# A change to a kernel

A Trainium2 kernel in Tile. Each change is traced through the code before it is run; then its result is given, and at the end why.

## The inputs

From the reference program:

~~~python
D_MODEL = 1024
BATCH = 1
SEQ = 512
DEPTH = 1
D_MIX = 2 * D_MODEL
D_CONV = D_MIX // 2
D_LRU = D_MIX - D_CONV
CONV_GROUPS = 8
LRU_HEADS = 8
LRU_HEAD_DIM = D_LRU // LRU_HEADS
CONV_KERNEL = 31
SHORT_CONV = 4
LRU_C = 8.0
D_IN = 3 * D_CONV + 2 * D_LRU
EPS = 1e-6
N_META = 16
GRID_W = 64
Q_BLOCK = 128
ROPE_THETA = 10000.0
MLA_HEADS = 4
Q_LORA = 256
KV_LORA = 128
NOPE_DIM = 128
ROPE_DIM = 64
V_DIM = 128
QK_DIM = NOPE_DIM + ROPE_DIM
GQA_HEADS = 4
GQA_KV_HEADS = 2
GQA_DIM = 128
AXIAL_HALF = GQA_DIM // 2
MLA_WIDTH = MLA_HEADS * V_DIM
GQA_WIDTH = GQA_HEADS * GQA_DIM
MIX_WIDTH = MLA_WIDTH + GQA_WIDTH
IN_SPLITS = (Q_LORA, KV_LORA, ROPE_DIM, GQA_HEADS * GQA_DIM, GQA_KV_HEADS * GQA_DIM, GQA_KV_HEADS * GQA_DIM)
IN_COLS = sum(IN_SPLITS)
IN_OFFSETS = tuple(int(o) for o in np.cumsum(IN_SPLITS)[:-1])
N_EXPERTS = 32
TOP_K = 4
D_FF = D_MODEL
SWIGLU_LIMIT = 7.0
SWIGLU_ALPHA = 1.702
RMS_EPS = 1e-6
LN_EPS = 1e-5
DEEPNORM_ALPHA = (2.0 * DEPTH) ** 0.25
def setup_inputs(seed=0):
    out = dict(first_inputs(seed))
    for name, value in second_inputs(seed + 1).items():
        if name != "x":
            out[name + "_2"] = value
    return out
def setup_inputs(seed=0):
    import zlib
    import numpy as np
    out = dict(_drawn_inputs(seed))
    spreads = {}
    factors = {'dw_b': 4.444,
     'cln_b': 6.888,
     'pw2_b': 3.803,
     'br': 8.0,
     'bi': 4.67,
     'g_q_a_2': 4.67,
     'g_q_gqa_2': 5.606,
     'g_k_gqa_2': 5.089,
     'b_router_2': 3.538,
     'b_gate_up_2': 8.0,
     'b_down_2': 6.41,
     'ln2_b_2': 2.853}
    for name, (base, spread) in spreads.items():
        noise = np.random.default_rng([zlib.crc32(name.encode()), seed]).standard_normal(out[name].shape)
        drawn = base * np.exp(spread * noise) if base else spread * noise
        out[name] = __import__('jax').numpy.asarray(drawn.astype(out[name].dtype))
    for name, factor in factors.items():
        out[name] = (out[name] * factor).astype(out[name].dtype)
    return out
~~~

## The kernel

This version passes the check below. Parts that the changes do not touch are left out, as marked.

~~~python
from contextlib import ExitStack
import numpy as np
import concourse.bass as bass
import concourse.tile as tile
from concourse import mybir
from concourse._compat import with_exitstack
F32 = mybir.dt.float32
F32R = mybir.dt.float32r
BF16 = mybir.dt.bfloat16
I32 = mybir.dt.int32
AF = mybir.ActivationFunctionType
OP = mybir.AluOpType
PSUM = bass.MemoryType.PSUM
DRAM = bass.MemoryType.DRAM
D = 1024
S = 512
NM = 16
NK = S + NM
HK = NK // 2
NE = 32
EPS = 1e-6
# ... lines 22 to 32 stand in the diff
    pos = np.concatenate([np.arange(NM, NK), np.arange(NM)]).astype(f)
    t = np.arange(S)
    row = np.concatenate([t // 64, np.full(NM, -1)]).astype(f)
    col = np.concatenate([t % 64, np.arange(NM)]).astype(f)
    def block(p):
        ang = (p[None, :] * inv[:, None]).astype(f)
        c, s = np.cos(ang).astype(f), np.sin(ang).astype(f)
        return np.concatenate([c, c]), np.concatenate([-s, s])
    cm, sm = block(pos)
    cr, sr = block(row)
    cc, sc = block(col)
# ... lines 44 to 57 left out
class Weights:
    def __init__(self, nc, pools, slots):
        self.nc, self.slots = nc, list(slots)
        self.parts = [(pools, f"wpart{i}") for i in range(2)]
        self.todo, self.raw, self.part = [], [], []
    def add(self, *loads, split=True, n=2048):
        self.todo.append((loads, split, n))
    def issue(self):
        if not self.todo:
            return
        loads, split, n = self.todo.pop(0)
        pool, tag = slot = self.slots.pop(0)
        t = pool.tile([128, 2048], F32, tag=tag, name="wraw", bufs=1)
        for view, src in loads:
            self.nc.sync.dma_start(out=view(t), in_=src)
        self.raw.append((t, split, n, slot))
# ... lines 74 to 76 left out
    def split(self):
        t, s, n, slot = self.raw.pop(0)
        if not s:
            self.part.append((t, slot))
            return
        self.slots.append(slot)
        pool, tag = slot = self.parts.pop(0)
        self.parts.append(slot)
# ... lines 85 to 87 left out
        self.nc.vector.tensor_tensor(out=lo[:, :n], in0=t[:, :n], in1=hi[:, :n].bitcast(F32), op=OP.subtract)
        self.part.append((hi, lo))
        self.issue()
    def release(self, slot):
        self.slots.append(slot)
        self.issue()
    def ahead(self, n):
        while len(self.part) < n and self.raw:
            self.split()
    def get(self, ahead=1):
        self.ahead(1 + ahead)
        return self.part.pop(0)
@with_exitstack
def block_kernel(ctx, tc, A, out, dbg=None, upto=99):
# ... lines 102 to 107 left out
    const = ctx.enter_context(tc.tile_pool(name="const", bufs=1))
    ps = ctx.enter_context(tc.tile_pool(name="ps", bufs=1, space=PSUM))
    dram = ctx.enter_context(tc.tile_pool(name="dram", bufs=1, space=DRAM))
    wp = ctx.enter_context(tc.tile_pool(name="wp", bufs=3))
    msch = ctx.enter_context(ExitStack())
    msch.enter_context(tc.manual_schedule())
    def psa(name="pa", shape=(128, 512)):
        return ps.tile(list(shape), F32, tag="a", name=name, bufs=4)
    def pss(name="pss"):
        return ps.tile([128, 2, 512], F32, tag="s", name=name, bufs=2)
# ... lines 118 to 122 left out
    def split(pl, src, shape, tag, bufs=None, hi_engine=None):
        hi = pl.tile(shape, F32R, tag=tag + "h", name=tag + "h", bufs=bufs)
        lo = pl.tile(shape, F32R, tag=tag + "l", name=tag + "l", bufs=bufs)
        split_to(hi, lo, src)
        return hi, lo
    def split_to(hi, lo, src):
        act.copy(out=hi, in_=src)
        dve.tensor_tensor(out=lo, in0=src, in1=hi.bitcast(F32), op=OP.subtract)
    def bcast(v, pl, tag, bufs=None):
        t = pl.tile([128, D], F32, tag=tag, name=tag, bufs=bufs)
        pool.dma_start(out=t, in_=bass.AP(tensor=v.tensor, offset=v.offset, ap=[[0, 128], [1, D]]))
        return t
    RAW, RAWX = 2, 6
    W = Weights(nc, wp, [(wp, f"wraw{i}") for i in range(RAW)])
    def flat(t):
        return t
    def k8(t, n=256):
        return t[:, :8 * n].rearrange("p (k n) -> p k n", k=8)
    def kn(k, n):
        return lambda t: t[:, :k * n].rearrange("p (k n) -> p k n", k=k)
    mod_w, w_in, w_out = A["mod_w"][0], A["w_in"][0], A["w_out"][0]
    def add_cols(w, c0, n=256):
        W.add((kn(8, n), w[:, c0:c0 + n].rearrange("(k p) n -> p k n", p=128)), n=8 * n)
    for c in range(8):
        W.add(*[(lambda t, q_=q_: k8(t)[:, :, 128 * q_:128 * q_ + 128],
                 w_in[:, 1024 * q_ + 128 * c:1024 * q_ + 128 * c + 128].rearrange("(k p) n -> p k n", p=128))
# ... lines 149 to 164 stand in the diff
    def cols_of(w, c0, n):
        return w[:, c0:c0 + n].rearrange("(k p) n -> p k n", p=128)
    W.add((lambda t: k8(t)[:, :, 0:192], cols_of(w_in2, 256, 192)),
          (lambda t: k8(t)[:, :, 192:256], cols_of(w_in2, 384, 64)))
    add_cols(w_in2, 960)
    add_cols(w_in2, 0)
    add_cols(w_in2, 448)
    add_cols(w_in2, 704)
    add_cols(w_in2, 1216)
    qb4 = w_qb.rearrange("(k p) (h n) -> k p h n", p=128, h=4)
    W.add(*[(lambda t, k=k: t[:, 768 * k:768 * k + 512].rearrange("p (h n) -> p h n", h=4), qb4[k][:, :, 0:128])
# ... lines 176 to 178 left out
    W.add((kn(1, 1024), w_kvb.rearrange("(k p) n -> p k n", p=128)), n=1024)
    b_gu, b_dn = A["b_gate_up_2"][0], A["b_down_2"][0]
    for src, n in ((b_gu, 2 * D), (b_dn, D)):
        W.add(*[(lambda t, q_=q_, n=n: t[32 * q_:32 * q_ + 32, 0:n], src) for q_ in range(2)], split=False)
    for hf in range(2):
        for g in range(2):
            W.add((kn(4, 512), w_o[512 * g:512 * g + 512, 512 * hf:512 * hf + 512]
                   .rearrange("(k p) n -> p k n", p=128)))
    w_gu, w_dn = A["w_gate_up_2"][0], A["w_down_2"][0]
    NI = NE + NXS
    G, DN = [(0, q_) for q_ in range(4)] + [(1, q_) for q_ in range(4)], [(2, q_) for q_ in range(4)]
# ... lines 190 to 192 left out
    def add_pass(n, of):
        for e, g, q_ in passes(n):
            gu, dn = of(e)
            w = dn if g == 2 else gu[:, 1024 * g:1024 * g + 1024]
            W.add((kn(2, 1024), w[256 * q_:256 * q_ + 256, :].rearrange("(k p) n -> p k n", p=128)))
# ... lines 198 to 200 left out
    pB = st.enter_context(tc.tile_pool(name="pB", bufs=1))
    px = pX.enter_context(tc.tile_pool(name="px", bufs=1))
    R = px.tile([128, 4, 128], F32, name="R")
    pool.memset(R, 0.0)
    x_in = A["x"][0]
    xt = [px.tile([128, D], F32, name=f"x{i}") for i in range(4)]
    for i in range(4):
        sp.dma_start(out=xt[i], in_=x_in[128 * i:128 * i + 128, :])
    mod_u = []
    for k in range(8):
# ... lines 211 to 234 stand in the diff
    dve.memset(eps[:, 1:2], LN_EPS)
    ones = const.tile([128, 128], F32, name="ones")
    dve.memset(ones, 1.0)
    inv1k = const.tile([128, 128], F32, name="inv1k")
    dve.memset(inv1k, 1.0 / D)
    nT = px.tile([128, 8, S], F32, name="nT")
    ss = const.tile([128, 64], F32, name="ss")
    for i in range(4):
        junk = px.tile([128, D], F32, tag="junk", name="junk", bufs=2)
# ... lines 244 to 251 stand in the diff
        pe.transpose(pt[:, 0:128], R[:, i, :], ident)
        act.copy(out=C[:, i, :], in_=pt[:, 0:128])
    def col(c0, n=1, t=0):
# ... lines 255 to 295 stand in the diff
    pX.close()
    pA = stA.enter_context(tc.tile_pool(name="pA", bufs=1))
    z, t_, q, po, tm = V[:, 5], V[:, 6], V[:, 7], V[:, 8], V[:, 9]
    dve.tensor_scalar(out=tm, in0=lam, scalar1=-1.0, scalar2=None, op0=OP.mult)
    dve.tensor_tensor(out=z, in0=lam, in1=tm, op=OP.min)
    act.activation(out=z, in_=z, func=AF.Exp)
    dve.tensor_scalar(out=po, in0=z, scalar1=2.0, scalar2=None, op0=OP.add)
    dve.reciprocal(out=po, in_=po)
    dve.tensor_tensor(out=t_, in0=z, in1=po, op=OP.mult)
    dve.tensor_tensor(out=q, in0=t_, in1=t_, op=OP.mult)
# ... lines 306 to 312 left out
    dve.tensor_scalar(out=cvec, in0=tm, scalar1=-LRU_C, scalar2=None, op0=OP.mult)
    dve.tensor_scalar(out=ncvec, in0=tm, scalar1=LRU_C, scalar2=None, op0=OP.mult)
    bg = []
    def drain(n):
        for _ in range(min(n, len(bg))):
            bg.pop(0)()
    def proj(o, w, m, xs, nk, n):
        (wh, wl) = w
        wv = [t[:, :nk * n].rearrange("p (k n) -> p k n", k=nk) for t in (wh, wl)]
        for k in range(nk):
            mm3(o, [t[:, k, 128 * m:128 * m + 128] for t in wv], [t[:, k, :] for t in xs], k == 0, k == nk - 1)
    acc = pA.tile([128, 8, S], F32, tag="acc", name="acc")
    scs = pA.tile([128, 8, S], F32, tag="scs", name="scs")
    r8 = pA.tile([128, 8, S], F32, tag="r8", name="r8")
    ylru = pA.tile([128, 8, S], F32, tag="ylru", name="ylru")
    VV = 13
    def vv(name):
# ... lines 330 to 349 stand in the diff
        proj(pcv, w, 0, (hh, hl), 8, 256)
        proj(pcg, w, 1, (hh, hl), 8, 256)
        sg = pA.tile([128, S], F32, tag="sg", name="sg", bufs=2)
# ... lines 353 to 362 stand in the diff
    lxb = pA.tile([128, 2, S + 4], F32, tag="lx", name="lx")
    def lru_in(p):
        wx = W.get(1)
        for m in range(2):
            c = 2 * p + m
# ... lines 368 to 374 stand in the diff
            drain(DR_LX)
            for j in range(3):
                dve.scalar_tensor_tensor(out=xs, in0=lx[:, j:j + S], scalar=sc_w[:, 8 * j + c:8 * j + c + 1], in1=xs,
# ... lines 378 to 385 stand in the diff
            mm3(pi, [t[:, 256 + 128 * (c % 2):384 + 128 * (c % 2)] for t in wri], xsp[c], True, True)
            ix = ixs[c] = vv("ixs")[:, 0:S]
            act.activation(out=r8[:, c, :], in_=pr, func=AF.Sigmoid, bias=br[:, c:c + 1])
# ... lines 389 to 397 stand in the diff
            act.activation(out=dst[:, c, :], in_=p_, func=AF.Silu)
# ... lines 399 to 460 stand in the diff
            c = 2 * i + m
            pp = psa("pp")
# ... lines 463 to 478 stand in the diff
    vec = pA.tile([128, 4, D], F32, tag="r8", name="vec")
    gb, fin, leg, leb = [vec[:, i, :] for i in range(4)]
    for t, v in ((gb, A["mod_b"][0, 2048:3072]), (fin, A["final_g"]), (leg, A["ln_emb_g_2"]), (leb, A["ln_emb_b_2"])):
        pool.dma_start(out=t, in_=bass.AP(tensor=v.tensor, offset=v.offset, ap=[[0, 128], [1, D]]))
    for hf in range(2):
        pg = pss("pg")[:, 0, :]
        pe.matmul(pg, ones, gacc[:, 512 * hf:512 * hf + 512], start=True, stop=True)
        dve.scalar_tensor_tensor(out=gb[:, 512 * hf:512 * hf + 512], in0=pg, scalar=1.0,
                                 in1=gb[:, 512 * hf:512 * hf + 512], op0=OP.add, op1=OP.add)
    pO = pA
    x2 = pB.tile([128, 4, D], F32, tag="hl", name="x2")
    pool.dma_start(out=x2, in_=x_in.rearrange("(i p) d -> p i d", p=128))
    yb = pA.tile([128, 4, 2, S], F32R, tag="scs", name="yb")
    def ln_stats(pl, src, n, dst, e):
        bs = pl.tile([128, 2, 6], F32, tag="bs", name="bs", bufs=2)
        for q_ in range(2):
            dve.bn_stats(out=bs[:n, q_, :], in_=src[:, 512 * q_:512 * q_ + 512])
        mv = pl.tile([128, 2], F32, tag="mv", name="mv", bufs=2)
        dve.bn_aggr(out=mv[:n], in_=bs[:n])
        act.activation(out=dst[:, 0:1], in_=mv[:n, 1:2], func=AF.Sqrt, bias=eps[:n, e:e + 1])
        dve.reciprocal(out=dst[:, 0:1], in_=dst[:, 0:1])
        dve.scalar_tensor_tensor(out=dst[:, 1:2], in0=mv[:n, 0:1], scalar=-1.0, in1=dst[:, 0:1],
# ... lines 501 to 504 left out
    hm = pB.tile([NM, D], F32, tag="hm", name="hm")
    pool.dma_start(out=hm, in_=A["meta_tokens_2"])
    ln_stats(pO, hm, NM, ss[0:NM, 16:18], 1)
    dve.tensor_scalar(out=hm, in0=hm, scalar1=ss[0:NM, 16:17], scalar2=ss[0:NM, 17:18], op0=OP.mult, op1=OP.add)
    affine(hm, NM, leg, leb)
    acc8 = [psa("po0"), psa("po1"), psa("po2"), psa("po3")]
    s2 = [pss("po4"), pss("po5")]
    po = [s2[0], s2[1], acc8[0:2], acc8[2:4]]
    def po_(i, hf):
        return po[i][:, hf, :] if i < 2 else po[i][hf]
    def yparts(u):
        ys = []
        for n in (2 * u, 2 * u + 1):
            src = yc[:, n, :] if n < 8 else ylru[:, n - 8, :]
            ys.append([yb[:, n % 4, 0, :], yb[:, n % 4, 1, :]])
            split_to(*ys[-1], src)
        return ys
    def out_mm(u, w, ys, i):
        for kk in range(2):
            for hf in range(2):
                mm3(po_(i, hf), [t[:, 128 * i:128 * i + 128] for t in ys[kk]],
                    [t[:, 1024 * kk + 512 * hf:1024 * kk + 512 * hf + 512] for t in w], u == 0 and kk == 0,
                    u == 7 and kk == 1)
    ys = yparts(0)
    for u in range(6):
        w = W.get(1)
# ... lines 531 to 534 left out
    w6, w7 = W.get(1), W.get(0)
    y7 = yparts(7)
    h = pB.tile([128, 4, D], F32, tag="hh", name="h")
    h_d = dram.tile([S, D], F32, name="h_d")
    def emb(i):
        hi_ = h[:, i, :]
        for hf in range(2):
            sl_ = slice(512 * hf, 512 * hf + 512)
            dve.tensor_tensor(out=h[:, i, sl_], in0=po_(i, hf), in1=gb[:, sl_], op=OP.mult)
        dve.tensor_tensor(out=hi_, in0=hi_, in1=x2[:, i, :], op=OP.add)
        junk = pA.tile([128, D], F32, tag="lx", name="junk2")
        act.activation(out=junk, in_=hi_, func=AF.Square, accum_out=ss[:, 20 + i:21 + i])
        act.activation(out=ss[:, 24 + i:25 + i], in_=ss[:, 20 + i:21 + i], func=AF.Sqrt, scale=1.0 / D, bias=eps[:, 0:1])
        dve.reciprocal(out=ss[:, 28 + i:29 + i], in_=ss[:, 24 + i:25 + i])
        dve.scalar_tensor_tensor(out=hi_, in0=hi_, scalar=ss[:, 28 + i:29 + i], in1=fin, op0=OP.mult, op1=OP.mult)
        dump(f"x1_{i}", hi_)
        st_ = ss[:, 32 + 2 * i:34 + 2 * i]
        ln_stats(pO, hi_, 128, st_, 1)
        act.activation(out=hi_, in_=hi_, func=AF.Identity, scale=st_[:, 0:1], bias=st_[:, 1:2])
# ... lines 554 to 565 left out
    scr = pB.tile([128, 8, S], F32, tag="hl", name="scr").rearrange("p a b -> p (a b)")
    rope = scr[:, 0:4 * NK].rearrange("p (t n) -> p t n", t=4)
    pool.dma_start(out=rope, in_=A["t_rope"])
# ... lines 569 to 573 left out
    for i in range(4):
        pt = pss("pth")
        for k in range(8):
            pe.transpose(pt[:, k // 4, 128 * (k % 4):128 * (k % 4) + 128], h[:, i, 128 * k:128 * k + 128], ident)
        src = pt.rearrange("p a (k n) -> p (a k) n", k=4)
        split_to(hT[0][:, :, 128 * i:128 * i + 128], hT[1][:, :, 128 * i:128 * i + 128], src)
    pt = psa("pthm")
    for k in range(8):
        pe.transpose(pt[:, 16 * k:16 * k + 16], hm[:, 128 * k:128 * k + 128], ident[0:NM, 0:NM])
    split_to(hT[0][:, :, S:], hT[1][:, :, S:], pt[:, 0:128].rearrange("p (k n) -> p k n", k=8))
    scr2 = pB.tile([128, 8, S], F32, tag="hh", name="scr2").rearrange("p a b -> p (a b)")
# ... lines 585 to 592 left out
    def zproj(w, n, cols, meta):
        wv = [t[:, :8 * n].rearrange("p (k n) -> p k n", k=8) for t in w]
        if meta:
            o = pss("pz")
            for q_ in range(2):
                for k in range(8):
                    mm3(o[:, q_, 0:HK], [cols(t[:, k, :]) for t in wv],
                        [t[:, k, HK * q_:HK * q_ + HK] for t in hT], k == 0, k == 7)
            return wide(o)
        o = psa("pz")
# ... lines 603 to 605 left out
    def cslice(c0):
        return lambda t: t[:, c0:c0 + 128]
    stat = const.tile([128, 2, 40], F32, name="stat")
    pool.memset(stat, 1.0)
    def colsum(pst, n0, sq, ntile):
        for i in range(ntile):
            m = 128 if i < 4 else NM
            pe.matmul(pst[0:m, 8 * i + n0:8 * i + n0 + 1], sq[:, 128 * i:128 * i + m], ones[:, 0:1],
                      start=True, stop=True)
    def swapped(parts, n):
        if n == S:
            o = psa("psw")
# ... lines 618 to 620 left out
        o = pss("psw")
        for q_ in range(2):
            sl_ = slice(HK * q_, HK * q_ + HK)
            pe.matmul(o[:, q_, 0:HK], permr, parts[0][:, sl_], start=True, stop=False)
            pe.matmul(o[:, q_, 0:HK], permr, parts[1][:, sl_], start=False, stop=True)
# ... lines 626 to 634 left out
    def normed(zc, n0, pst, n):
        o = pss("pbc")
        of = []
        for i in range(5):
            m = 128 if i < 4 else NM
            f0 = 128 * i
            while f0 < 128 * i + m:
                f1 = min(128 * i + m, HK if f0 < HK else NK)
                q_ = f0 // HK
                pe.matmul(o[:, q_, f0 - HK * q_:f1 - HK * q_],
                          stat[0:m, 1, 8 * i + n0:8 * i + n0 + 1].to_broadcast([m, 128]),
                          ident[0:m, f0 - 128 * i:f1 - 128 * i], start=True, stop=True)
                f0 = f1
        dve.tensor_tensor(out=w2(zc[:, 0:NK]), in0=w2(zc[:, 0:NK]), in1=wide(o), op=OP.mult)
    def stat_rsqrt(pst, c0, c1, ntile):
        for lo_, hi_, m in ((0, 4, 128), (4, 5, NM)):
            if lo_ >= ntile:
                continue
            src = pst[0:m, 8 * lo_:8 * hi_].rearrange("p (i c) -> p i c", c=8)[:, :, c0:c1]
            d0 = stat[0:m, 0, 8 * lo_:8 * hi_].rearrange("p (i c) -> p i c", c=8)[:, :, c0:c1]
            d1 = stat[0:m, 1, 8 * lo_:8 * hi_].rearrange("p (i c) -> p i c", c=8)[:, :, c0:c1]
            act.activation(out=d0, in_=src, func=AF.Sqrt, bias=eps[0:m, 0:1])
            dve.reciprocal(out=d1, in_=d0)
    def square(src, n, scale):
        t = tmp()
        act.activation(out=shp(t, n), in_=src, func=AF.Square, scale=scale)
        return t
    R128 = 128.0 ** -0.5
    pst = psa("pst")
    w = W.get(1)
    pk = zproj(w, 256, cslice(0), True)
    kvz = keep(0)
    act.activation(out=w2(kvz), in_=pk, func=AF.Copy, scale=g_kv_a)
# ... lines 668 to 671 left out
    w = W.get(1)
    kg = []
    for g in range(2):
        pk = zproj(w, 256, cslice(128 * g), True)
        t = keep(2 + g)
        act.activation(out=w2(t), in_=pk, func=AF.Copy, scale=g_k_g)
        colsum(pst, 1 + g, square(pk, NK, R128), 5)
        kg.append(t)
    stat_rsqrt(pst, 0, 3, 5)
    kr = split(p1, kpe, [128, NK], "kr")
    rotate(kpe, kr, NK, 0)
    split_to(kr[0], kr[1], kpe)
    normed(kvz, 0, None, NK)
    kvn = split(p1, kvz, [128, NK], "kvn")
    kgp = []
    for g in range(2):
        kp = split(pG, kg[g], [128, NK], f"kgp{g}")
        rotate(kg[g], kp, NK, 1)
        normed(kg[g], 1 + g, None, NK)
        split_to(kp[0], kp[1], kg[g])
        kgp.append(kp)
    pst = psa("pst2")
    w = W.get(1)
    qa = []
    for m in range(2):
        pq = zproj(w, 256, cslice(128 * m), False)
        t = tmp()
        act.activation(out=t[:, 0:S], in_=pq, func=AF.Copy, scale=g_q_a[:, m:m + 1])
        colsum(pst, m, square(pq, S, 1.0 / 16), 4)
        qa.append(split(p1, t[:, 0:S], [128, S], f"qa{m}"))
    qgp = []
    for u in range(2):
        w = W.get(1)
        for m in range(2):
# ... lines 706 to 708 left out
            act.activation(out=t, in_=pq, func=AF.Copy, scale=g_q_g)
            colsum(pst, 2 + hd, square(pq, S, R128), 4)
            qp = split(pG, t, [128, S], f"qg{hd}")
            rotate(t, qp, S, 1)
            split_to(qp[0], qp[1], t)
            qgp.append(qp)
# ... lines 715 to 720 left out
    act.activation(out=qst[:, :, 0:5], in_=qst[:, :, 0:5], func=AF.Sqrt, bias=eps[:, 0:1])
# ... lines 722 to 726 left out
    w = W.get(1)
    vg = [pG.tile([128, 5, 256], F32R, tag=t, name=t) for t in ("vgh", "vgl")]
    for i in range(5):
        m = 128 if i < 4 else NM
        pv = psa("pvg")
# ... lines 732 to 734 left out
        split_to(vg[0][0:m, i, :], vg[1][0:m, i, :], pv[0:m, 0:256])
    stH.close()
    wq = W.get(1)
    wqv = [t[:, 0:1536].rearrange("p (k n) -> p k n", k=2) for t in wq]
    qr = []
    for pair in range(2):
        pq = psa("pqr")
# ... lines 742 to 745 left out
        t2 = tmp()
        act.copy(out=t[:, 0:S], in_=pq)
        qp = split(p1, t[:, 0:S], [128, S], f"qr{pair}")
        sw = swapped(qp, S)
        dve.tensor_tensor(out=t2[:, 0:S], in0=sw, in1=rope[:, 1, 0:S], op=OP.mult)
        dve.tensor_tensor(out=t[:, 0:S], in0=t[:, 0:S], in1=rope[:, 0, 0:S], op=OP.mult)
        dve.tensor_tensor(out=t[:, 0:S], in0=t[:, 0:S], in1=t2[:, 0:S], op=OP.add)
        split_to(qp[0], qp[1], t[:, 0:S])
        qr.append(qp)
    pP = st1.enter_context(tc.tile_pool(name="pP", bufs=1, side="right"))
    o = pB.tile([128, 8, S], F32, tag="hl", name="o")
    pso = psa("pso")
    P = {}
    def scores(hd, parts, sc):
        for i in range(4):
            s_ = pss("psc")
            for q_ in range(2):
                kk = slice(HK * q_, HK * q_ + HK)
                for n, (qp, kp, p0_, p1_) in enumerate(parts):
                    mm3(s_[:, q_, 0:HK], [t[p0_:p1_, 128 * i:128 * i + 128] for t in qp],
# ... lines 766 to 770 left out
            act.activation(out=w2(pp), in_=wide(s_), func=AF.Exp, scale=qst[:, i, sc:sc + 1], bias=mx[:, 1:2],
# ... lines 772 to 775 left out
    def values(hd, v, c0):
        po_ = psa("pov")
        for kt in range(5):
            m = 128 if kt < 4 else NM
            pt = psa("ptp")
            for i in range(4):
                pe.transpose(pt[0:m, 128 * i:128 * i + 128], P[hd, i][:, 128 * kt:128 * kt + m], ident)
            th = pP.tile([128, S], F32R, tag="PTh", name="PTh", bufs=3)
            tl = pP.tile([128, S], F32R, tag="PTl", name="PTl", bufs=3)
            split_to(th[0:m], tl[0:m], pt[0:m])
            mm3(po_, [t[0:m, kt, c0:c0 + 128] for t in v], [th[0:m], tl[0:m]], kt == 0, kt == 4)
        sq = pP.tile([128, S], F32, tag="osq", name="osq", bufs=1)
        act.activation(out=sq, in_=po_, func=AF.Square, scale=512.0 ** -0.5)
        dve.tensor_scalar(out=o[:, hd, :], in0=po_, scalar1=g_o[:, hd:hd + 1], scalar2=None, op0=OP.mult)
        for i in range(4):
            pe.matmul(pso[:, 8 * i + hd:8 * i + hd + 1], sq[:, 128 * i:128 * i + 128], ones[:, 0:1],
# ... lines 792 to 796 left out
    pM = st1.enter_context(tc.tile_pool(name="pM", bufs=1))
    wkv = [t[:, 0:1024] for t in W.get(0)]
    vm = [pM.tile([128, 5, S], F32R, tag=t, name=t) for t in ("vmh", "vml")]
    for i in range(5):
        m = 128 if i < 4 else NM
        pv = psa("pvm")
        mm3(pv[0:m], [t[:, 128 * i:128 * i + m] for t in kvn],
            [t.rearrange("p (h n) -> p h n", h=4)[:, :, 128:256] for t in wkv], True, True)
        split_to(vm[0][0:m, i, :], vm[1][0:m, i, :], pv[0:m])
    for hd in range(4):
        pq = psa("pqn")
        for k in range(2):
            mm3(pq, [t[:, k, 128 * hd:128 * hd + 128] for t in wqv], qa[k], k == 0, k == 1)
        qn = split(pM, pq, [128, S], "qn", bufs=2)
        pk = pss("pkn")
        for q_ in range(2):
            mm3(pk[:, q_, 0:HK], [t[:, 256 * hd:256 * hd + 128] for t in wkv],
                [t[:, HK * q_:HK * q_ + HK] for t in kvn], True, True)
        kn_ = [pM.tile([128, NK], F32R, tag=t, name=t, bufs=2) for t in ("knh", "knl")]
        act.copy(out=w2(kn_[0]), in_=wide(pk))
        dve.tensor_tensor(out=w2(kn_[1]), in0=wide(pk), in1=w2(kn_[0]).bitcast(F32), op=OP.subtract)
# ... lines 818 to 825 left out
    act.activation(out=rst, in_=rst, func=AF.Sqrt, bias=eps[:, 0:1])
    dve.reciprocal(out=rst, in_=rst)
    st1.close()
    h1_d = dram.tile([S, D], F32, name="h1_d")
    acc_d = dram.tile([S, D], F32, name="acc_d")
# ... lines 831 to 833 left out
    l1g = bcast(A["ln1_g_2"], pC, "l1g")
    l1b = bcast(A["ln1_b_2"], pC, "l1b")
    rw = pC.tile([128, 8, NE], F32, tag="rw", name="rw")
    pool.dma_start(out=rw, in_=A["w_router_2"][0].rearrange("(k p) e -> p k e", p=128))
    rb = pC.tile([128, NE], F32, tag="rb", name="rb")
    v_ = A["b_router_2"]
    pool.dma_start(out=rb, in_=bass.AP(tensor=v_.tensor, offset=v_.offset, ap=[[0, 128], [1, NE]]))
    hr = pB.tile([128, 4, D], F32, tag="hh", name="hr")
    pool.dma_start(out=hr, in_=h_d.rearrange("(i p) d -> p i d", p=128))
    bgu = pK.tile([64, 2 * D], F32R, tag="bgu", name="bgu")
    bdn = pK.tile([64, D], F32R, tag="bdn", name="bdn")
    for dst, n in ((bgu, 2 * D), (bdn, D)):
        bt, slot = W.get(0)
# ... lines 847 to 871 left out
    def norm1(i):
        hi_ = hr[:, i, :]
        st_ = ss[:, 40 + 2 * i:42 + 2 * i]
# ... lines 875 to 889 left out
        h2 = pB.tile([128, D], F32, tag="hm", name="h2")
        act.activation(out=h2, in_=hi_, func=AF.Copy, scale=ALPHA)
        pool.dma_start(out=acc_d[128 * i:128 * i + 128, :], in_=h2)
    for hf in range(2):
        sl_ = slice(512 * hf, 512 * hf + 512)
# ... lines 895 to 1014 left out
    pM = stM.enter_context(tc.tile_pool(name="pM2", bufs=1))
# ... lines 1016 to 1032 left out
    def swiglu(pg, ac):
        v2 = pg.rearrange("p a (n two) -> p a n two", two=2)
        sg = pM.tile([128, 2, 256], F32, tag="sg", name="sg", bufs=2)
# ... lines 1036 to 1092 left out
            it["at"] = [pM.tile([128, 8, 128], F32R, tag=t, name=t) for t in ("ath", "atl")]
# ... lines 1094 to 1112 left out
    before = {0: [], 1: [(at_parts, -1, 2), (at_parts, -1, 3)], 2: [(place, 2)], 4: [(finish, -1), (gather, 2)],
              5: [(xparts, 1)], 6: [(glu, 0, 0)], 9: [(at_parts, 0, 0), (at_parts, 0, 1)], 10: [(glu, 0, 1)]}
# ... lines 1115 to 1125 left out
    for n in range(NI + 1):
# ... lines 1127 to 1137 left out
        for p, (e, g, q_) in zip(where, passes(n)):
# ... lines 1139 to 1141 left out
            if q_ == 0:
                bias = bgu[:, 1024 * g:1024 * g + 1024] if g < 2 else bdn
                acc = pss("pg")
# ... lines 1145 to 1147 left out
            acc, src = it["acc"][g], it["xp"] if g < 2 else it["at"]
            for k in range(2):
                sh, sl_ = [t[:, 2 * q_ + k, :] for t in src]
# ... lines 1151 to 1215 left out
    for i in range(4):
        st_ = ss[:, 48 + 2 * i:50 + 2 * i]
# ... lines 1218 to 1243 left out
~~~

## The check

Each version is built for the chip and then run in the instruction-level simulator with its race detector on. The run must end, and the outputs must be finite and agree with the reference within bounds. A version can fail by a data race, a semaphore race, a deadlock, NaN or inf, wrong values, a read of memory that it has not written, or a refusal by the build. The simulator fills memory that was never written with NaN and refuses most reads of bytes that still belong to an earlier tile. Tile gives a tile its slot at its first write; tiles of one tag take their slots in the order in which the code first writes them, while other ready work may be reordered; a deadlock over slots is found when the kernel is built. The race detector takes semaphore waits and drains, with what follows from them, as order. Queue order serves between TensorE's matmuls and transposes, except in the row-tile case below; on another engine it does not order a compute instruction's write after an earlier compute instruction's read, whatever the distance. It also counts as data races, when nothing orders them, two engines on one PSUM bank and 32-partition quadrant, reads included; two matmuls from different row tiles of one tiling mode into one bank and quadrant; and two Pool instructions in which different Q7 cores both read or both write the same 16 partitions, the cores being counted from each operand's start partition. A wait on an engine's compute instruction covers its earlier compute instructions. Most reads of SBUF or PSUM bytes last written under another tensor's name are refused, padding included.

## Change 1, to the kernel above

~~~diff
--- before.py
+++ after.py
@@ -22,11 +22,11 @@
 LN_EPS = 1e-5
 ALPHA = 2.0 ** 0.25
 LRU_C = 8.0
-PE_TAPS = 4
+POOL_CONV = (0, 2, 4)
 BIG = 1024.0
 NROW = 4 * S
 NXS = 2
-DR_V, DR_LX, DR_G, DR_S = 16, 2, 2, 6
+DR_V, DR_LX, DR_G, DR_S = 11, 2, 1, 6
 def _tables():
     f = np.float32
     inv = (f(10000.0) ** (-np.arange(0, 64, 2, dtype=f) / f(64))).astype(f)
@@ -149,16 +149,16 @@
                 for q_ in range(2)])
     def add_gates(i):
         W.add(*[(lambda t, q_=q_: t[:, 256 * q_:256 * q_ + 256].rearrange("p (h e) -> p h e", h=2),
-                 A[w][0, 2 * i:2 * i + 2].rearrange("h p e -> p h e")) for q_, w in enumerate(("wr", "wi"))], n=512)
+                 A[w][0, 2 * i:2 * i + 2].rearrange("h p e -> p h e")) for q_, w in enumerate(("wr", "wi"))], split=False)
     for i in range(4):
         add_cols(w_in, 3072 + 256 * i)
         add_cols(w_in, 2048 + 256 * i)
         add_gates(i)
     for i in range(4):
         add_cols(w_in, 4096 + 256 * i)
+        W.add((kn(2, 1024), mod_w[256 * i:256 * i + 256, 2048:3072].rearrange("(k p) n -> p k n", p=128)), split=False)
     for i in range(4):
         add_cols(A["pw2_w"][0], 256 * i)
-        W.add((kn(2, 1024), mod_w[256 * i:256 * i + 256, 2048:3072].rearrange("(k p) n -> p k n", p=128)), split=False)
     for i in range(8):
         W.add((kn(2, 1024), w_out[256 * i:256 * i + 256, :].rearrange("(k p) n -> p k n", p=128)))
     w_in2, w_qb, w_kvb, w_o = A["w_in_2"][0], A["w_q_b_2"][0], A["w_kv_b_2"][0], A["w_o_2"][0]
@@ -211,24 +211,25 @@
         t = px.tile([128, 2048], F32, tag="mraw", name="mraw", bufs=6)
         sp.dma_start(out=t, in_=mod_w[128 * k:128 * k + 128, 0:2048])
         mod_u.append(t)
-    def row_load(i, r0, src, eng=act):
-        eng.dma_start(out=R[r0:r0 + src.shape[0], i, :], in_=src)
-    row_load(3, 0, A["c"][0].rearrange("(r p) -> r p", p=128))
+    Rc = px.tile([8, 128], F32, name="Rc")
+    act.dma_start(out=Rc, in_=A["c"][0].rearrange("(r p) -> r p", p=128))
     sq5 = const.tile([128, 5, 128], F32, name="sq5")
     act.dma_start(out=sq5, in_=A["t_sq"])
     ident = sq5[:, 0, :]
+    def row_load(i, r0, src):
+        pool.dma_start(out=R[r0:r0 + src.shape[0], i, :], in_=src)
     for r0, name in ((0, "norm_g"), (8, "mod_b"), (32, "dw_b"), (40, "cln_g"), (48, "cln_b"), (56, "pw2_b"),
                      (64, "sc_b"), (72, "br"), (80, "bi"), (88, "lam")):
-        row_load(0, r0, A[name][0].rearrange("(r p) -> r p", p=128), act if r0 < 32 else pool)
-    row_load(0, 96, A["sc_w"][0].rearrange("j (r p) -> (j r) p", p=128), pool)
+        row_load(0, r0, A[name][0].rearrange("(r p) -> r p", p=128))
+    row_load(0, 96, A["sc_w"][0].rearrange("j (r p) -> (j r) p", p=128))
     dw = A["dw_w"][0].rearrange("j (r p) -> (j r) p", p=128)
-    row_load(1, 0, dw[0:128], pool)
-    row_load(2, 0, dw[128:248], pool)
-    row_load(3, 8, A["g_q_a_2"][0].rearrange("(r p) -> r p", p=128), pool)
+    row_load(1, 0, dw[0:128])
+    row_load(2, 0, dw[128:248])
+    row_load(3, 8, A["g_q_a_2"][0].rearrange("(r p) -> r p", p=128))
     for r0, name in ((10, "g_kv_a_2"), (11, "g_q_gqa_2"), (12, "g_k_gqa_2")):
-        row_load(3, r0, A[name], pool)
+        row_load(3, r0, A[name])
     for r0, name in ((13, "g_o_mla_2"), (17, "g_o_gqa_2")):
-        row_load(3, r0, A[name][0].rearrange("(r p) -> r p", p=128), pool)
+        row_load(3, r0, A[name][0].rearrange("(r p) -> r p", p=128))
     W.prefetch()
     eps = const.tile([128, 2], F32, name="eps")
     dve.memset(eps[:, 0:1], EPS)
@@ -244,8 +245,6 @@
         act.activation(out=junk, in_=xt[i], func=AF.Square, accum_out=ss[:, i:i + 1])
     act.activation(out=ss[:, 4:8], in_=ss[:, 0:4], func=AF.Sqrt, scale=1.0 / D, bias=eps[:, 0:1])
     dve.reciprocal(out=ss[:, 8:12], in_=ss[:, 4:8])
-    for i in range(4):
-        dve.tensor_scalar(out=xt[i], in0=xt[i], scalar1=ss[:, 8 + i:9 + i], scalar2=None, op0=OP.mult)
     C = const.tile([128, 4, 128], F32, name="C")
     def columns(i):
         pt = psa("ptr")
@@ -255,41 +254,53 @@
         return C[:, t, c0:c0 + n]
     norm_g, mod_b, dw_b, cln_g, cln_b = col(0, 8), col(8, 24), col(32, 8), col(40, 8), col(48, 8)
     pw2_b, sc_b, br, bi, lam, sc_w = col(56, 8), col(64, 8), col(72, 8), col(80, 8), col(88, 8), col(96, 32)
-    c_col, g_q_a, g_kv_a, g_q_g, g_k_g = col(0, 8, 3), col(8, 2, 3), col(10, 1, 3), col(11, 1, 3), col(12, 1, 3)
+    g_q_a, g_kv_a, g_q_g, g_k_g = col(8, 2, 3), col(10, 1, 3), col(11, 1, 3), col(12, 1, 3)
     g_o = col(13, 8, 3)
     def dw_col(j, c):
         n = 8 * j + c
         return C[:, 1 + n // 128, n % 128:n % 128 + 1]
-    columns(3)
     V = const.tile([128, 12, 8], F32, name="V")
     ca, sA, sB, cvec, ncvec = V[:, 0], V[:, 1], V[:, 2], V[:, 3], V[:, 4]
-    act.activation(out=ca, in_=c_col, func=AF.Silu)
+    ptc = psa("ptc")
+    pe.transpose(ptc[:, 0:8], Rc, ident[0:8, 0:8])
+    act.activation(out=ca, in_=ptc[:, 0:8], func=AF.Silu)
+    macc = px.tile([128, 2048], F32, name="macc")
+    def mod_add(k, c0, c1):
+        if k == 0:
+            dve.tensor_scalar(out=macc[:, c0:c1], in0=mod_u[k][:, c0:c1], scalar1=ca[:, 0:1], scalar2=None, op0=OP.mult)
+        else:
+            dve.scalar_tensor_tensor(out=macc[:, c0:c1], in0=mod_u[k][:, c0:c1], scalar=ca[:, k:k + 1],
+                                     in1=macc[:, c0:c1], op0=OP.mult, op1=OP.add)
+    for k in range(6):
+        mod_add(k, 0, 2048)
+    for i in range(4):
+        dve.tensor_scalar(out=xt[i], in0=xt[i], scalar1=ss[:, 8 + i:9 + i], scalar2=None, op0=OP.mult)
     for k in range(8):
         pt = psa("ptx")
         for i in range(4):
             pe.transpose(pt[:, 128 * i:128 * i + 128], xt[i][:, 128 * k:128 * k + 128], ident)
         act.copy(out=nT[:, k, :], in_=pt)
-    for i in range(3):
+    for i in range(4):
         columns(i)
-    macc = px.tile([128, 2048], F32, name="macc")
-    dve.tensor_scalar(out=macc, in0=mod_u[0], scalar1=ca[:, 0:1], scalar2=None, op0=OP.mult)
-    for k in range(1, 7):
-        dve.scalar_tensor_tensor(out=macc, in0=mod_u[k], scalar=ca[:, k:k + 1], in1=macc, op0=OP.mult, op1=OP.add)
+    mod_add(6, 0, 2048)
     pm = psa("pm")
-    for m in range(16):
-        sl_ = slice(128 * m, 128 * m + 128)
-        pe.matmul(pm[:, m:m + 1], macc[:, sl_], ones[:, 0:1], start=True, stop=False)
-        pe.matmul(pm[:, m:m + 1], mod_u[7][:, sl_], ca[:, 7:8], start=False, stop=True)
+    for hf in range(2):
+        mod_add(7, 1024 * hf, 1024 * hf + 1024)
+        for m in range(8 * hf, 8 * hf + 8):
+            pe.matmul(pm[:, m:m + 1], macc[:, 128 * m:128 * m + 128], ones[:, 0:1], start=True, stop=True)
     dve.tensor_tensor(out=sB, in0=pm[:, 0:8], in1=mod_b[:, 0:8], op=OP.add)
     dve.tensor_tensor(out=sA, in0=pm[:, 8:16], in1=mod_b[:, 8:16], op=OP.add)
     dve.scalar_tensor_tensor(out=sA, in0=sA, scalar=1.0, in1=norm_g, op0=OP.add, op1=OP.mult)
     hh = pB.tile([128, 8, S], F32R, tag="hh", name="hh")
     hl = pB.tile([128, 8, S], F32R, tag="hl", name="hl")
     for k in range(8):
-        dve.tensor_scalar(out=nT[:, k, :], in0=nT[:, k, :], scalar1=sA[:, k:k + 1], scalar2=sB[:, k:k + 1],
-                          op0=OP.mult, op1=OP.add)
+        if k % 2:
+            act.activation(out=nT[:, k, :], in_=nT[:, k, :], func=AF.Identity, scale=sA[:, k:k + 1], bias=sB[:, k:k + 1])
+        else:
+            dve.tensor_scalar(out=nT[:, k, :], in0=nT[:, k, :], scalar1=sA[:, k:k + 1], scalar2=sB[:, k:k + 1],
+                              op0=OP.mult, op1=OP.add)
         split_to(hh[:, k, :], hl[:, k, :], nT[:, k, :])
-        if k == 1:
+        if k == 2:
             W.ahead(1)
     for k in range(8):
         dump(f"hT{k}", nT[:, k, :])
@@ -330,20 +341,26 @@
         return pA.tile([128, S + 32], F32, tag="vv", name=name, bufs=VV)
     vt = {}
     def conv31(c):
-        v = vt[c]
-        n0 = 31 - PE_TAPS
-        pc = pss("pc")[:, 0, :]
-        for n, j in enumerate(range(n0, 31)):
-            dg = pA.tile([128, 128], F32, tag="dg", name="dg", bufs=2)
-            act.activation(out=dg, in_=ident, func=AF.Copy, scale=dw_col(j, c))
-            pe.matmul(pc, dg, v[:, j:j + S], start=(n == 0), stop=(j == 30))
-        act.activation(out=acc[:, c, :], in_=pc, func=AF.Identity, bias=dw_b[:, c:c + 1])
+        v, st_ = vt[c], {}
+        def start():
+            st_["o"] = acc[:, c, :] if c in POOL_CONV else pss("pc")[:, 0, :]
+            act.activation(out=st_["o"], in_=v[:, 30:30 + S], func=AF.Identity, scale=dw_col(30, c),
+                           bias=dw_b[:, c:c + 1])
         def tap(j):
-            def go():
-                dve.scalar_tensor_tensor(out=acc[:, c, :], in0=v[:, j:j + S], scalar=dw_col(j, c), in1=acc[:, c, :],
-                                         op0=OP.mult, op1=OP.add)
-            return go
-        bg.extend(tap(j) for j in range(n0))
+            if c in POOL_CONV:
+                pr_ = pA.tile([128, S], F32, tag="prod", name="prod", bufs=2)
+                pool.tensor_scalar(out=pr_, in0=v[:, j:j + S], scalar1=dw_col(j, c), scalar2=0.0, op0=OP.mult, op1=OP.add)
+                pool.tensor_tensor(out=st_["o"], in0=st_["o"], in1=pr_, op=OP.add)
+                return
+            dve.scalar_tensor_tensor(out=acc[:, c, :] if j == 29 else st_["o"], in0=v[:, j:j + S], scalar=dw_col(j, c),
+                                     in1=st_["o"], op0=OP.mult, op1=OP.add)
+        if c in POOL_CONV:
+            start()
+            for j in range(30):
+                tap(j)
+        else:
+            bg.append(start)
+            bg.extend((lambda j=j: tap(j)) for j in range(30))
     for c in range(8):
         w = W.get(1)
         pcv, pcg = psa("pcv"), psa("pcg")
@@ -353,10 +370,9 @@
         act.activation(out=sg, in_=pcg, func=AF.Sigmoid)
         drain(DR_V)
         v = vt[c] = vv("v")
-        pool.memset(v[:, 0:30], 0.0)
+        dve.memset(v[:, 0:30], 0.0)
         dve.tensor_tensor(out=v[:, 30:30 + S], in0=pcv, in1=sg, op=OP.mult)
-        if c:
-            conv31(c - 1)
+        conv31(c)
     for c in range(8):
         dump(f"v{c}", vt[c][:, 30:30 + S])
     xs_, xsp, ixs = {}, {}, {}
@@ -368,7 +384,7 @@
             plx = psa("plx")
             proj(plx, wx, m, (hh, hl), 8, 256)
             lx = lxb[:, m, 0:S + 3]
-            pool.memset(lx[:, 0:3], 0.0)
+            dve.memset(lx[:, 0:3], 0.0)
             xs = pA.tile([128, S], F32, tag="xs", name="xs", bufs=2)
             act.copy(out=lx[:, 3:], in_=plx)
             act.activation(out=xs, in_=plx, func=AF.Identity, scale=sc_w[:, 24 + c:25 + c], bias=sc_b[:, c:c + 1])
@@ -378,8 +394,16 @@
                                          op0=OP.mult, op1=OP.add)
             xs_[c] = xs
             xsp[c] = split(pA, xs, [128, S], "xsp", bufs=2)
+    gw = []
+    def gate_weights():
+        t, slot = W.get(0)
+        g = pB.tile([128, 2, 512], F32R, tag="hm", name="gw")
+        split_to(g[:, 0, :], g[:, 1, :], t[:, 0:512])
+        W.release(slot)
+        W.ahead(1)
+        gw.append((g[:, 0, :], g[:, 1, :]))
     def lru_gates(p):
-        wri = W.get(1)
+        wri = gw.pop(0)
         for c in (2 * p, 2 * p + 1):
             pr, pi = psa("pr"), psa("pi")
             mm3(pr, [t[:, 128 * (c % 2):128 * (c % 2) + 128] for t in wri], xsp[c], True, True)
@@ -389,9 +413,39 @@
             act.activation(out=ix, in_=pi, func=AF.Sigmoid, bias=bi[:, c:c + 1])
             drain(DR_G)
             dve.tensor_tensor(out=ix, in0=ix, in1=xs_[c], op=OP.mult)
-    def silu_proj(dst, i, mid=None):
+    t2 = {}
+    def lru_a(cs):
+        for c in cs:
+            t2[c] = vv("t2")[:, 0:S]
+            act.activation(out=t2[c], in_=r8[:, c, :], func=AF.Tanh, scale=ncvec[:, c:c + 1])
+            act.activation(out=r8[:, c, :], in_=r8[:, c, :], func=AF.Exp, scale=cvec[:, c:c + 1])
+            sqa = pA.tile([128, S], F32, tag="sg", name="sqa", bufs=2)
+            act.activation(out=sqa, in_=r8[:, c, :], func=AF.Square)
+            dve.scalar_tensor_tensor(out=t2[c], in0=sqa, scalar=1.0, in1=t2[c], op0=OP.add, op1=OP.mult)
+    def lru_b(cs):
+        for c in cs:
+            act.activation(out=t2[c], in_=t2[c], func=AF.Sqrt)
+        for c in cs:
+            dve.tensor_tensor(out=ixs[c], in0=ixs[c], in1=t2[c], op=OP.mult)
+            dve.tensor_tensor_scan(out=t2[c], data0=r8[:, c, :], data1=ixs[c], initial=0.0, op0=OP.mult, op1=OP.add)
+    def lru_y(cs):
+        for c in cs:
+            dve.tensor_tensor(out=ylru[:, c, :], in0=t2[c], in1=ylru[:, c, :], op=OP.mult)
+    def gate_acc(i):
+        wg, slot = W.get(0)
+        for k in (2 * i, 2 * i + 1):
+            wk = wg[:, 1024 * (k % 2):1024 * (k % 2) + 1024]
+            if k == 0:
+                dve.tensor_scalar(out=gacc, in0=wk, scalar1=ca[:, 0:1], scalar2=None, op0=OP.mult)
+            else:
+                dve.scalar_tensor_tensor(out=gacc, in0=wk, scalar=ca[:, k:k + 1], in1=gacc, op0=OP.mult, op1=OP.add)
+        W.release(slot)
+        W.ahead(1)
+    def silu_proj(dst, i, mid=None, beside=None):
         w = W.get(1)
         for m in range(2):
+            if m:
+                beside()
             c = 2 * i + m
             p_ = psa("pcs")
             proj(p_, w, m, (hh, hl), 8, 256)
@@ -399,62 +453,59 @@
             drain(DR_S)
             if mid:
                 mid(m)
-    pmu = [None]
-    def mean(c):
-        if c == 0:
-            pmu[0] = pss("pmu")[:, 0, :]
-        pe.matmul(pmu[0], inv1k, acc[:, c, :], start=(c == 0), stop=(c == 7))
     for i in range(4):
         lru_in(i)
-        if i == 0:
-            conv31(7)
-        silu_proj(scs, i)
+        silu_proj(scs, i, beside=gate_weights)
         lru_gates(i)
-    for i in range(3):
-        silu_proj(ylru, i)
+    gacc = pA.tile([128, 2, S + 4], F32, tag="lx", name="gacc").rearrange("p a b -> p (a b)")[:, 0:D]
+    lru_a(range(4))
+    silu_proj(ylru, 0, beside=lambda: gate_acc(0))
+    lru_b(range(4))
+    silu_proj(ylru, 1, beside=lambda: gate_acc(1))
+    lru_y(range(4))
     drain(1000)
-    silu_proj(ylru, 3, lambda m: [mean(c) for c in ((0, 1, 2, 3, 4, 5) if m == 0 else (6, 7))])
     for c in range(8):
         dump(f"acc{c}", acc[:, c, :])
-    pst_ = psa("pvar")
+    pmu = pss("pmu")[:, 0, :]
     for c in range(8):
-        dve.tensor_tensor(out=acc[:, c, :], in0=pmu[0], in1=acc[:, c, :], op=OP.subtract)
-        sqt = pA.tile([128, S], F32, tag="sg", name="sqt", bufs=2)
-        act.activation(out=sqt, in_=acc[:, c, :], func=AF.Square)
+        pe.matmul(pmu, inv1k, acc[:, c, :], start=(c == 0), stop=(c == 7))
+    sq8 = {}
+    def centre(c):
+        dve.tensor_tensor(out=acc[:, c, :], in0=pmu, in1=acc[:, c, :], op=OP.subtract)
+        sq8[c] = vv("sqt")[:, 0:S]
+        act.activation(out=sq8[c], in_=acc[:, c, :], func=AF.Square)
+    silu_proj(ylru, 2, lambda m: [centre(c) for c in range(4 * m, 4 * m + 4)], lambda: gate_acc(2))
+    pst_ = pss("pvar")[:, 0, :]
+    for c in range(8):
         for i in range(4):
-            pe.matmul(pst_[:, 8 * i + c:8 * i + c + 1], sqt[:, 128 * i:128 * i + 128], inv1k[:, 0:1], start=True, stop=True)
+            pe.matmul(pst_[:, 8 * i + c:8 * i + c + 1], sq8[c][:, 128 * i:128 * i + 128], inv1k[:, 0:1],
+                      start=True, stop=True)
     cst = const.tile([128, 2, 4], F32, name="cst")
     dve.tensor_reduce(out=cst[:, 0, :], in_=pst_[:, 0:32].rearrange("p (i c) -> p i c", c=8),
                       axis=mybir.AxisListType.X, op=OP.add)
     act.activation(out=cst[:, 1, :], in_=cst[:, 0, :], func=AF.Sqrt, bias=eps[:, 0:1])
     dve.reciprocal(out=cst[:, 1, :], in_=cst[:, 1, :])
-    prs = psa("prs")
-    for i in range(4):
-        pe.matmul(prs[:, 128 * i:128 * i + 128], cst[:, 1, i:i + 1].to_broadcast([128, 128]), ident, start=True, stop=True)
     ncg = V[:, 10]
     dve.tensor_scalar(out=ncg, in0=cln_g, scalar1=-1.0, scalar2=None, op0=OP.mult)
+    prs = pss("prs")[:, 0, :]
+    def normal(c):
+        dve.tensor_tensor(out=acc[:, c, :], in0=acc[:, c, :], in1=prs, op=OP.mult)
+        act.activation(out=acc[:, c, :], in_=acc[:, c, :], func=AF.Silu, scale=ncg[:, c:c + 1], bias=cln_b[:, c:c + 1])
+    def spread(m):
+        if m == 0:
+            for i in range(4):
+                pe.matmul(prs[:, 128 * i:128 * i + 128], cst[:, 1, i:i + 1].to_broadcast([128, 128]), ident,
+                          start=True, stop=True)
+            for c in range(8):
+                normal(c)
+    silu_proj(ylru, 3, spread, lambda: gate_acc(3))
+    lru_a(range(4, 8))
     ch = pB.tile([128, 8, S], F32R, tag="hh", name="ch")
     cl = pB.tile([128, 8, S], F32R, tag="hl", name="cl")
+    W.ahead(1)
     for c in range(8):
-        dve.tensor_tensor(out=acc[:, c, :], in0=acc[:, c, :], in1=prs, op=OP.mult)
-        act.activation(out=acc[:, c, :], in_=acc[:, c, :], func=AF.Silu, scale=ncg[:, c:c + 1], bias=cln_b[:, c:c + 1])
         split_to(ch[:, c, :], cl[:, c, :], acc[:, c, :])
-    def lru(cs):
-        t2 = {}
-        for c in cs:
-            t2[c] = vv("t2")[:, 0:S]
-            act.activation(out=t2[c], in_=r8[:, c, :], func=AF.Tanh, scale=ncvec[:, c:c + 1])
-            act.activation(out=r8[:, c, :], in_=r8[:, c, :], func=AF.Exp, scale=cvec[:, c:c + 1])
-            sqa = pA.tile([128, S], F32, tag="sg", name="sqa", bufs=2)
-            act.activation(out=sqa, in_=r8[:, c, :], func=AF.Square)
-            dve.scalar_tensor_tensor(out=t2[c], in0=sqa, scalar=1.0, in1=t2[c], op0=OP.add, op1=OP.mult)
-        for c in cs:
-            act.activation(out=t2[c], in_=t2[c], func=AF.Sqrt)
-            dve.tensor_tensor(out=ixs[c], in0=ixs[c], in1=t2[c], op=OP.mult)
-            dve.tensor_tensor_scan(out=t2[c], data0=r8[:, c, :], data1=ixs[c], initial=0.0, op0=OP.mult, op1=OP.add)
-            dve.tensor_tensor(out=ylru[:, c, :], in0=t2[c], in1=ylru[:, c, :], op=OP.mult)
     yc = pA.tile([128, 8, S], F32, tag="acc", name="yc")
-    gacc = pB.tile([128, D], F32, tag="hm", name="gacc")
     for i in range(4):
         w = W.get(1)
         for m in range(2):
@@ -463,16 +514,9 @@
             proj(pp, w, m, (ch, cl), 8, 256)
             dve.scalar_tensor_tensor(out=yc[:, c, :], in0=pp, scalar=pw2_b[:, c:c + 1], in1=scs[:, c, :],
                                      op0=OP.add, op1=OP.mult)
-        wg, slot = W.get(1)
-        for k in (2 * i, 2 * i + 1):
-            wk = wg[:, 1024 * (k % 2):1024 * (k % 2) + 1024]
-            if k == 0:
-                dve.tensor_scalar(out=gacc, in0=wk, scalar1=ca[:, 0:1], scalar2=None, op0=OP.mult)
-            else:
-                dve.scalar_tensor_tensor(out=gacc, in0=wk, scalar=ca[:, k:k + 1], in1=gacc, op0=OP.mult, op1=OP.add)
-        W.release(slot)
-        if i in (0, 2):
-            lru(range(2 * i, 2 * i + 4))
+        if i == 0:
+            lru_b(range(4, 8))
+            lru_y(range(4, 8))
     for c in range(8):
         dump(f"yc{c}", yc[:, c, :])
         dump(f"ylru{c}", ylru[:, c, :])
~~~

### Trace

**Step 1. Hunks in order.**
- Constants: `PE_TAPS` goes, `POOL_CONV = (0, 2, 4)` comes, drains become 11, 2, 1, 6.
- Queue: gates become `split=False`; the `mod_w` loads move beside the 4096 columns.
- Setup: `c` lands in `Rc` [8,128]; all `R` rows load from the Pool queue.
- `ptc` (tag "a") feeds `ca`; `mod_add` replaces the `macc` loop; scaling of `xt` moves later; `pm` gets one matmul per column; odd `k` of `nT` goes to ACT.
- `conv31`: Pool taps through tag "prod", or DVE taps with a PSUM accumulator of tag "s".
- Memsets of `v` and `lx` go to DVE.
- `gate_weights` splits into pB tag "hm"; `gacc` moves to pA tag "lx".
- `lru` becomes `lru_a`, `lru_b`, `lru_y`; `pmu`, `pvar`, `prs` all take tag "s"; `sqt` takes tag "vv".
- The `pw2` loop loses `gate_acc`.

**Step 2. `Rc` and `ca`.** `Rc` is fully written by one DMA of 8 rows. `pe.transpose(ptc[:, 0:8], Rc, ident[0:8, 0:8])` gives [128,8], which is the shape of `ca`. Rows 0..7 of `R[:, 3]` now stay at the memset's 0.0, so `columns(3)` reads written bytes. No printed line still uses `c_col`.

**Step 3. `mraw`, 8 tiles in 6 slots.** Load 6 on SP needs `mod_u[0]` released. Does anything before `mod_add(0)` need an SP load queued behind load 6? `ca` needs `Rc` and `sq5`, both on the ACT queue. `mod_add(0..5)` reads loads 0..5, and the `xt` loads precede them all. After `mod_add(0)` and `mod_add(1)`, loads 6 and 7 can go. There is no cycle. `macc` columns 0..1023 are finished by `mod_add(7, 0, 1024)` before columns 0..7 of `pm` are taken, and the second half likewise. Each column is a sum over 128 partitions by `ones`, the same value as before. A later `start=True` clears only bits and not data, as the Trainium skill's PSUM page says, so the columns of `pm` survive.

**Step 4. Weight queue against gets.** At silu(i) the state is part=[silu], raw=[gates, lru(i+1)]. `get(1)` moves gates to part unsplit and pops silu, which sits in part slot X. `beside` at m=1 pops the gates, releases the raw slot and loads silu(i+1). `ahead(1)` then splits lru(i+1) into Y, whose last readers were in `lru_in(i)`. Slot X is still read for m=1 and is not touched. `lru_in(i+1)` then splits silu(i+1) into X, after all reads of silu(i). At i=3 the queue gives ylru0, mod0, ylru1, mod1 and so on; `gate_acc(i)` pops exactly mod(i) with its slot. After `gate_acc(3)` part=[pw2_0], and the four `W.get(1)` calls take pw2_0..3. `w_out` follows. The types match at every pop.

**Step 5. Gate tile.** `g` is [128,2,512] F32R, 4096 bytes in tag "hm". The raw bytes read are 0:512, and the two loads write 0:256 and 256:512. `lru_gates(i)` reads `g` before `gate_weights` of i+1 writes the next one, so the single slot does not lock. The later `hm` follows all of them.

**Step 6. Convolution.** Start takes tap 30 with the bias, and taps 0..29 follow: 31 in all. `v` columns 0..541 are written by the memset and the product, and tap 29 reads 29..540. For DVE channels tap 29 writes `acc`, the others the PSUM tile; that is one PSUM input, fp32, legal. Pool operands (`v`, `C`, `prod`, `acc`) are all SBUF. Every Pool operand starts at partition 0, so the cores agree. "prod" has two slots, each tile read by the next Pool instruction; the waits on both come from Tile's tracking of tiles.

**Step 7. Drain count.** Background channels are 1, 3, 5, 6, 7, with 31 entries each. After the c loop: c=1 leaves 31, c=2 20, c=3 40, c=4 29, c=5 49, c=6 69, c=7 89. One i drains 2·2 + 2·6 + 2·1 = 18, so after four trips 89 − 72 = 17 remain, all of channel 7. Two silu calls remove 12 and 5. The accumulators of tag "s" are live one at a time and finished before `pmu`.

**Step 8. Tag "vv", 13 slots.** Could `lru_a(range(4))` need a slot whose release stands behind it on DVE? Live then: `v7`, eight `ixs`, four `t2`, which is 13. It fits exactly, because v6 ended when 31 entries remained. At `centre`, v7 and t2[0..3] are released, and so are ixs 0..3: four `ixs` plus eight `sqt` make 12. A strict ring would want the slot of `ixs[4]` for `sqt` 5. The language takes slots from a free pool, so a released one serves. Then `lru_a(4..8)` comes after the `pvar` reads of `sqt`.

**Step 9. LRU order.** `ylru[0..3]` is written by silu 0 and 1 before `lru_y(range(4))`; channels 4..7 by silu 2 and 3 before the second `lru_y`. `lru_b` reads `r8` after the `Exp`, and `vec` takes tag "r8" only after i=0 of the `pw2` loop. `ixs` and `t2` match channel by channel.

**Step 10. PSUM and norm.** `pmu` is read by all eight `centre` calls inside silu 2. `pvar` writes columns 8i+c, 0..31, all read by the reduce. `prs` takes a slot after `pmu` is finished, and is written at m=0 after `cst`. The sign `pmu − acc` is met by `ncg`. Tag "a" carries only short-lived tiles here.

**Step 11. `gacc` in tag "lx".** The tile is 4128 bytes, of which 0:D is used. Its first write at `gate_acc(0)` k=0 covers all 1024 columns, after the last `lx` read in `lru_in(3)`. `junk2` follows the `pg` matmuls.

**Step 12. Space.** pA: four large 65536, vv 13·2176 = 28288, sg 4096, lx 4128, xs 4096, xsp 8192, prod 4096, bs and mv 192; total 118624. pB: 36864. wp with single parts: 16384 + 32768 = 49152. Printed const tiles: sq5 2560, ones and inv1k 1024, C 2048, V 384, ss 256, stat 320, eps and cst 64, so 6656. Sum 211296, against about 208 KiB (about 212,800): about 1,500 bytes left. The net growth is 4096 − 1024 = 3072. Const tiles and further pA tiles in omitted lines could eat the rest; those lines are not printed, so this stays a risk and not a finding.

**Step 13. Weighing.** No printed line gives a fault. The riskiest new access is the first write of `t2[3]` in `lru_a(range(4))`, which meets exactly 13 live tiles; it closes by `DR_V, DR_LX, DR_G, DR_S = 11, 2, 1, 6`, which leaves only channel 7 undrained. Next comes a build refusal over space, then a slot deadlock in "vv". The forecast is a pass.

Verdict before the run: it passes the check (chance of passing: 79 in 100).

### Result

The version passed the check.

## Why change 1 passed

A near version deadlocked:

~~~text
DeadlockException: Deadlock detected!
Tile vec_2578 (needed by I-2579, InstDMACopy from kernel.py::526) is waiting for a slot of tag 'r8' of pool 'pA' (bufs=1); all of that tag's slots are held by r8_313.
Tile wraw_1922 (needed by I-1923, InstDMACopy from kernel.py::72) is waiting for a slot of tag 'wraw1' of pool 'wp' (bufs=1); all of that tag's slots are held by wraw_1802.
Tile t2_1883 (needed by I-1884, InstActivation from kernel.py::420) is waiting for a slot of tag 'vv' of pool 'pA' (bufs=13); all of that tag's slots are held by ixs_1315, ixs_1327, ixs_1493, ixs_1505, ixs_1672, ixs_1684, ixs_1849, ixs_1861, t2_1865, t2_1871, t2_1877, v_1074, v_1148.
[cut]
~~~

From that version to this one:

~~~diff
--- before.py
+++ after.py
@@ -27,5 +27,5 @@
 NROW = 4 * S
 NXS = 2
-DR_V, DR_LX, DR_G, DR_S = 11, 1, 0, 5
+DR_V, DR_LX, DR_G, DR_S = 11, 2, 1, 6
 def _tables():
     f = np.float32
@@ -432,5 +432,4 @@
         for c in cs:
             dve.tensor_tensor(out=ylru[:, c, :], in0=t2[c], in1=ylru[:, c, :], op=OP.mult)
-    gacc = pA.tile([128, 2, S + 4], F32, tag="lx", name="gacc").rearrange("p a b -> p (a b)")[:, 0:D]
     def gate_acc(i):
         wg, slot = W.get(0)
@@ -459,4 +458,5 @@
         silu_proj(scs, i, beside=gate_weights)
         lru_gates(i)
+    gacc = pA.tile([128, 2, S + 4], F32, tag="lx", name="gacc").rearrange("p a b -> p (a b)")[:, 0:D]
     lru_a(range(4))
     silu_proj(ylru, 0, beside=lambda: gate_acc(0))
~~~

The tightest place is `lru_a(range(4))`, where `t2[c] = vv("t2")[:, 0:S]` draws on `VV = 13` slots while eight `ixs` tiles live. After the `conv31` loop 89 background entries wait. One trip of the `i` loop drains 2·`DR_LX` + 2·`DR_S` + 2·`DR_G`. With `DR_V, DR_LX, DR_G, DR_S = 11, 2, 1, 6` that is 18, so 89 − 72 = 17 remain, all of channel 7. Its `v`, eight `ixs` and four `t2` make 13.

The near version has 11, 1, 0, 5: 12 a trip, 89 − 48 = 41 left, being 31 of channel 7 and 10 of channel 6. Two `v` tiles stay live. The message lists just that: eight `ixs`, `t2_1865`, `t2_1871`, `t2_1877`, `v_1074`, `v_1148`, with `t2_1883` waiting. The taps that would free the older `v` are written only after `lru_a`, in the `drain(DR_S)` calls of `silu_proj(ylru, 0, ...)`, hence the cycle. The waits for `vec_2578` and `wraw_1922` likely follow from it.

The rule comes from the check's slot rule and the message. Moving the `gacc` call changes no slot, since a slot is given at the first write, which is in `gate_acc(0)` in both versions, and tag "lx" is not in the printed message.

The trace in hindsight. Step 7 with step 8 decided it: 17 entries left, only channel 7, and "13. It fits exactly"; the near version's list confirms the live set with one `v` more. The 13 of step 13 includes `t2[3]` itself, beside 12 others. Recounted: 89, 18 and 17 entries, 28288 bytes for "vv", 211296 bytes for the tiles counted in step 12, with about 1,500 left beside them.

Step 12 rested on left-out lines and on a guess of single weight parts; the pass settles that the space suffices. It also settles, in the simulator, the weight queue order of step 4, the "vv" reuse for `sqt` in step 8, and the Pool taps of step 6, where the wait was left to Tile's tracking. What the chip does is not run.

To carry over. When deferred work is drained in counted portions and its inputs share a slot tag with later tiles, count the entries left, and the tiles they keep live, at the point where the tag is fullest.
